# A change to a kernel

A Trainium2 kernel in raw Bass. Each change is traced through the code before it is run; then its result is given, and at the end why.

## The inputs

From the reference program:

~~~python
D_MODEL = 1024
BATCH = 1
SEQ = 256
DEPTH = 1
NSA_HEADS = 8
NSA_KV_GROUPS = 2
NSA_HEAD_DIM = 64
NSA_WIDTH = NSA_HEADS * NSA_HEAD_DIM
NSA_KV_WIDTH = NSA_KV_GROUPS * NSA_HEAD_DIM
CMP_LEN = 32
CMP_STRIDE = 16
CMP_HIDDEN = 256
SEL_BLOCK = 64
SEL_TOPN = 16
WINDOW = 512
Q_BLOCK = 128
ROPE_THETA = 500000.0
ROPE_DIM = NSA_HEAD_DIM // 4
RET_HEADS = 4
RET_QK_DIM = 128
RET_V_DIM = 256
RET_QK_WIDTH = RET_HEADS * RET_QK_DIM
RET_V_WIDTH = RET_HEADS * RET_V_DIM
RET_CHUNK = 128
RET_ROPE_BASE = 10000.0
RMS_EPS = 1e-6
GN_EPS = 1e-6
PROJ_SIZES = (
    NSA_WIDTH,
    NSA_KV_WIDTH,
    NSA_KV_WIDTH,
    NSA_KV_WIDTH,
    NSA_KV_WIDTH,
    NSA_KV_WIDTH,
    NSA_KV_WIDTH,
    NSA_HEADS * 3,
    NSA_WIDTH,
    RET_QK_WIDTH,
    RET_QK_WIDTH,
    RET_V_WIDTH,
    RET_V_WIDTH,
    D_MODEL,
    D_MODEL,
)
PROJ_TOTAL = sum(PROJ_SIZES)
N_MEM = 256
SSD_EXPAND = 2
D_INNER = SSD_EXPAND * D_MODEL
SSD_HEAD_DIM = 64
SSD_HEADS = D_INNER // SSD_HEAD_DIM
def setup_inputs(seed=0):
    out = dict(first_inputs(seed))
    for name, value in second_inputs(seed + 1).items():
        if name != "x":
            out[name + "_2"] = value
    return out
def setup_inputs(seed=0):
    import zlib
    import numpy as np
    out = dict(_drawn_inputs(seed))
    spreads = {}
    factors = {'b_nsa_gate': 3.271,
     'cmp_pe_k': 8.0,
     'cmp_pe_v': 6.053,
     'norm_mix_2': 2.699,
     'conv_b_2': 3.283,
     'ssd_norm_2': 3.26,
     'q_a_norm_2': 8.0,
     'kv_a_norm_2': 6.017,
     'norm_xattn_2': 8.0,
     'norm_mem_2': 8.0,
     'b_router_group_2': 29.56,
     'b_router_expert_2': 34.92,
     'norm_final_2': 7.885,
     'd_skip_2': 3.025,
     'norm_moe_2': 8.0}
    for name, (base, spread) in spreads.items():
        noise = np.random.default_rng([zlib.crc32(name.encode()), seed]).standard_normal(out[name].shape)
        drawn = base * np.exp(spread * noise) if base else spread * noise
        out[name] = jnp.asarray(drawn.astype(out[name].dtype))
    for name, factor in factors.items():
        out[name] = (out[name] * factor).astype(out[name].dtype)
    return out
~~~

## The kernel

This version passes the check below. Parts that the changes do not touch are left out, as marked.

~~~python
import numpy as np
import concourse.bass as bass
from concourse import mybir
from contextlib import ExitStack
P, TT, S, DM = 128, 2, 256, 1024
UW = 2048
NRAW, NSPL = 3, 3
EPS = 1e-6
TWO_PI = 6.283185307179586
PI_PARTS = (6.28125, 1.93500518798828125e-3, 3.019916050561733e-7)
NEXP = 32
TS = 32
NSLOT = 512
NOVER = (NSLOT - 1) // TS + 1
# ... lines 15 to 27 stand in the diff
               ("dt_b", 32), ("a_log", 32), ("d_skip", 32), ("b_rt", 36), ("w2k", 256), ("w2v", 128)):
    SMALL[_n] = (sum(w for _, w in SMALL.values()), _w)
# ... lines 30 to 33 left out
    def add(name, src, rows, cols, nk=4):
# ... lines 35 to 89 left out
def pair_plan():
    pairs = []
    for n in range(NEXP // 2):
        pairs.append(("e", n))
        if n in (3, 4, 5, 7, 9, 11, 13, 14):
            pairs.append(("o", len(pairs) - n - 1))
    return pairs
# ... lines 97 to 187 left out
def program(nc, x_d, mem_d, pos_d, cst_d, sml_d, dec_d, npost_d, nfin_d, w_d, ew_d, out_d):
# ... lines 189 to 191 left out
    NU = len(units)
# ... lines 193 to 196 left out
    PAIRS = pair_plan()
    NT = len(PAIRS)
    PLACE = [n + NEXP // 2 * (kind == "o") for kind, n in PAIRS]
# ... lines 200 to 202 left out
    with ctx:
        base = 16512
        def at(name, off, shape, dt=f32):
            n = 4 if dt != bf16 else 2
            size = n * int(np.prod(shape[1:]))
            assert off + size <= 229344, (name, off + size)
            return nc.alloc_sbuf_tensor_at(name, shape, dt, offset=off)
        KB = 1024
# ... lines 211 to 221 left out
        stat = at("stat", o, [P, 256]); o += KB
        ropt = at("ropt", o, [P, 8, TT * 16]); o += KB
        posi = at("posi", o, [P, TT], i32); o += 32
        A = o
# ... lines 226 to 228 left out
        C = lambda n: sub(CONST, cst, n)
        D = lambda n: sub(SMALL, sml, n)
        ident, tri, stri, ones = C("ident"), C("tri"), C("stri"), C("ones")
        a = A
        xn = at("xn", a, [P, TT, DM])
# ... lines 234 to 313 left out
        memt = at("memt", A + 8 * KB, [P, TT, DM])
        kx = at("kx", A + 16 * KB, [P, 8, S])
        vx = at("vx", A + 24 * KB, [P, TT, DM])
# ... lines 317 to 326 stand in the diff
            return t
# ... lines 328 to 333 stand in the diff
        cnt = small("cnt", [NEXP, P])
        flt = small("flt", [NEXP, P])
        tally = small("tally", [P, 2, NEXP])
        match = at("match", a[0], [P, NOVER, NEXP])
        mval = at("mval", a[0] + 2 * KB, [P, NOVER, NEXP])
        nfin = small("nfin", [P, DM])
# ... lines 340 to 342 left out
        codes = small("codes", [P, NPAIR, 4])
        upto = small("upto", [P, 4, NPAIR + 1])
        which_pair = small("which_pair", [P, 4, NPAIR])
        which_slot = at("which_slot", a[0], [P, 4, P])
        sT = small("sT", [P, 2, S], f32r)
        islot = small("islot", [P, P])
# ... lines 349 to 364 stand in the diff
        RSTD, NMAX, SUMS, RSUM, GF, CMAX, CSUM, CGATE, GATE, MISC = 32, 64, 80, 96, 112, 128, 144, 160, 192, 240
        CW, CB_ = SMALL["conv_w"][0], SMALL["conv_b"][0]
        MAXN = {("S", u): u + 1 for u in range(16)} | {("mS", u): 17 + u for u in range(16)} | {("xS", h): 33 + h for h in range(4)}
        ps = [ctx.enter_context(nc.psum_tensor(f"ps{i}", [P, 512], f32)) for i in range(8)]
        sems = {}
        def sem(name):
            if name not in sems:
                sems[name] = ctx.enter_context(nc.semaphore(name))
            return sems[name]
        raw_loaded = [sem(f"raw_loaded{i}") for i in range(NRAW)]
        hi_ready, lo_ready, weights_used = sem("hi_ready"), sem("lo_ready"), sem("weights_used")
# ... lines 376 to 390 left out
        def halves(v, do, sync, buf, hi, lo, k0, ready):
# ... lines 392 to 395 left out
            for j in range(2):
                b3 = buf[:, j, :].rearrange("p (c s) -> p c s", s=S)
                d = slice(k0 + 2 * j, k0 + 2 * j + 2)
                v.scalar_tensor_tensor(lo[:, d, :], b3, 0.5, hi[:, d, :].bitcast(f32), ALU.mult, ALU.subtract).then_inc(sem(ready), 1)
        MLA_FILL = [n for name in ("xbc1", "xbc2", "xbc3", "xbc4", "xbc5", "gm0", "gm1") for n in UNIT[name]]
        block = ctx.enter_context(nc.Block())
        ring_loaded = [sem(f"ring_loaded{i}") for i in range(NRING)]
        @block.sync
        def _(sp):
            further = {}
            for t in range(TT):
                sp.dma_start(x[:, t, :], x_d[:, t, :]).then_inc(sem(f"x{t}_loaded"), 16)
            sp.dma_start(cst[:, :], cst_d).then_inc(sem("cst_loaded"), 16)
            sp.dma_start(raw[:, 0, :], w_d[0]).then_inc(raw_loaded[0], 16)
            sp.dma_start(sml[:, :], sml_d).then_inc(sem("sml_loaded"), 16)
            sp.dma_start(posi[:, :], pos_d).then_inc(sem("pos_loaded"), 16)
            for n in range(1, NRAW):
                sp.dma_start(raw[:, n, :], w_d[n]).then_inc(raw_loaded[n], 16)
            with sp.Fori(1, NU // NRAW) as i:
                for j in range(NRAW):
                    sp.wait_ge(lo_ready, i * NRAW + (j + 1 - NRAW))
                    sp.dma_start(raw[:, j, :], w_d[bass.ds(i * NRAW + j, 1), :, :].rearrange("u p n -> (u p) n")).then_inc(raw_loaded[j], 16)
            for n in range(NU // NRAW * NRAW, NU):
                sp.wait_ge(lo_ready, n + 1 - NRAW)
                sp.dma_start(raw[:, n % NRAW, :], w_d[n]).then_inc(raw_loaded[n % NRAW], 16)
            sp.wait_ge(weights_used, UNIT["wp1"][-1] + 1)
# ... lines 422 to 432 stand in the diff
                    sp.wait_ge(sem(("first_used", "gu_full", "y_full")[which_part]), held + 1)
                dst = ring[n % NRING]
                if kind == "e":
                    sp.dma_start(dst, ew_d[3 * k + part]).then_inc(ring_loaded[n % NRING], 16)
                    continue
                if part == 0:
                    sp.wait_ge(sem("over_ready"), 1)
                    which = sp.value_load(overi[0:1, 0, k:k + 1], min_val=0, max_val=NEXP - 1)
                    more = sp.value_load(overi[0:1, 1, k:k + 1], min_val=0, max_val=1)
# ... lines 442 to 447 stand in the diff
                pool.wait_ge(hi_ready, value)
                for q in range(4):
                    c = slice(q * UW // 4, (q + 1) * UW // 4)
                    ins = pool.tensor_tensor(wlo[:, j, c], raw[:, j, c], whi[:, j, c].bitcast(f32), ALU.subtract)
                ins.then_inc(lo_ready, 1)
            with pool.Fori(0, NU // NSPL) as i:
                for j in range(NSPL):
                    lo(i * NSPL + (j + 1), j)
# ... lines 456 to 462 stand in the diff
            def hi_upto(last):
                while made[0] <= min(last, NU - 1):
# ... lines 465 to 468 left out
                    act.activation(whi[:, n % NSPL, :], raw[:, n % NRAW, :], ACT.Copy).then_inc(hi_ready, 1)
                    made[0] += 1
            def norm_squares(name, src, dst, tiles=range(TT)):
                for t in tiles:
                    act.activation(dst[:, t, :], src[:, t, :], ACT.Square, accum_out=stat[:, STAT[name] + t:STAT[name] + t + 1]).then_inc(sem("squares_" + name), 1)
            def hi_parts(name, nct, k0, gain=None, c0=0):
                for c in range(c0, nct):
# ... lines 476 to 478 left out
                    act.activation(xhi[:, k0 + c, :], pj(job)[:, c % 2 * S:c % 2 * S + S], ACT.Copy,
                                   scale=1.0 if gain is None else gain[:, c:c + 1]).then_inc(sem("xhi_ready"), 1)
# ... lines 481 to 506 left out
            act.activation(stat[:, 192:240], stat[:, 192:240], ACT.Tanh, scale=0.5).then_inc(sem("gates_tanh"), 1)
# ... lines 508 to 512 left out
            act.activation(xchi[:, :, :, :], xcf[:, :, :, :], ACT.Copy).then_inc(sem("xchi_ready"), 1)
            hi_upto(UNIT["w1v"][1] + 2)
            hi_upto(UNIT["zn"][1] + 2)
            def silu_gate(name, dst, c0):
                for j in range(2):
                    tanh_half((name, j), dst[:, c0 + 2 * j:c0 + 2 * j + 2, :]).then_inc(sem("tanh_" + name), 1)
            silu_gate("zn", znT, 0)
            act.wait_ge(sem("gelu_in"), 1)
            act.activation(hg[:, 2, :], hg[:, 1, :], ACT.Tanh, scale=0.7978845608028654).then_inc(sem("gelu_tanh"), 1)
# ... lines 522 to 526 left out
            def exps(S_, u, p_buf, sums, width0):
                act.wait_ge(sem("max_ready"), MAXN[(S_, u)])
                for t in range(TT):
                    c = slice(0, width0) if t == 0 else slice(width0, width0 + S)
                    k = 2 * (u % 8)
                    ins = act.activation(p_buf[:, c], pj((S_, u))[:, c], ACT.Exp, bias=stat[:, NMAX + k + t:NMAX + k + t + 1],
                                         accum_out=stat[:, sums + k + t:sums + k + t + 1])
# ... lines 534 to 540 left out
                exps("S", u, pr[:, u % 2, :], SUMS, P)
# ... lines 542 to 562 left out
            for t in range(TT):
                if t:
                    act.wait_ge(sem("squares_post"), 2)
                for i in range(2):
                    wait_full(act, (f"wo{i}", t))
                    k = STAT["post"] + 2 * t + i
                    act.activation(pr[:, i, :], pj((f"wo{i}", t))[:, :], ACT.Square, accum_out=stat[:, k:k + 1]).then_inc(sem("squares_post"), 1)
                act.wait_ge(sem("x1_ready"), t + 1)
                act.activation(xn[:, t, :], x[:, t, :], ACT.Square, accum_out=stat[:, STAT["u"] + t:STAT["u"] + t + 1]).then_inc(sem("squares_u"), 1)
            hi_upto(UNIT["wo1"][1] + 2)
            hi_parts("u", 8, 0, D("g_mix"))
            def conv_first(i):
                for j in range(2):
# ... lines 576 to 581 left out
                    for c in range(2):
                        k = 4 * i + 2 * j + c
                        act.activation(cv[:, j, c, :], pj(job)[:, c * S:c * S + S], ACT.Identity,
                                       scale=sml[:, CW + 72 + k:CW + 73 + k], bias=sml[:, CB_ + k:CB_ + k + 1]).then_inc(sem("conv_first"), 1)
# ... lines 586 to 589 left out
            for name, dst, w, junk, stat_, c0 in (("pa", pa, 416, 0, "qa", 32), ("pb", pb, 288, 384, "ck", 0)):
# ... lines 591 to 595 left out
                for t in range(TT):
                    wait_done(act, (name, t))
                    act.activation(qm[:, t, junk:junk + width], dst[:, t, c0:c0 + width], ACT.Square,
                                   accum_out=stat[:, STAT[stat_] + t:STAT[stat_] + t + 1]).then_inc(sem("squares_qa"), 1)
# ... lines 600 to 642 left out
            act.activation(dts[:, 5, 0:32], D("a_log"), ACT.Exp).then_inc(sem("dt_exp"), 1)
# ... lines 644 to 653 left out
            def scan_unit(n, half):
# ... lines 655 to 658 left out
                for j in range(2):
                    if n[0] == "z":
                        wait_full(act, (n, j))
                        act.activation(zt[:, j, 512 * k:512 * k + 512], pj((n, j))[:, :], ACT.Tanh, scale=0.5).then_inc(sem("tanh_z"), 1)
# ... lines 663 to 669 left out
            for i in range(8):
# ... lines 671 to 685 left out
                act.activation(yt[:, 1, :], zt[:, t, 512 * g:512 * g + 512], ACT.Square, accum_out=stat[:, STAT["y"] + i:STAT["y"] + i + 1]).then_inc(sem("squares_y"), 1)
# ... lines 687 to 695 left out
            for t in range(TT):
                hi_upto(UNIT["wp1"][1] + 1 + t)
                wait_done(act, ("wp1", t))
                act.activation(xn[:, t, :], x[:, t, :], ACT.Square, accum_out=stat[:, STAT["h"] + t:STAT["h"] + t + 1]).then_inc(sem("squares_h"), 1)
# ... lines 700 to 714 left out
            def cross_hi(h):
                wait_full(act, ("xO", h))
                act.activation(xhi[:, 8 + 2 * h:10 + 2 * h, :], pj(("xO", h))[:, :].rearrange("p (c s) -> p c s", s=S), ACT.Copy).then_inc(sem("xhi_ready"), 1)
# ... lines 718 to 733 left out
            for t in range(TT):
                wait_done(act, ("xo1", t))
# ... lines 736 to 748 stand in the diff
                act.activation(yhl[:, 0, :], ps[3][:, :], ACT.Copy, scale=w)
                act.activation(yhl[:, 1, :], ps[3][:, :], ACT.Copy, scale=w).then_inc(sem("y_hi_ready"), 1)
            for j in range(NT):
                silu(j)
                if j == 4:
                    act.wait_ge(sem("over_ready"), 1)
                    act.dma_start(nfin[:, :], nfin_d).then_inc(sem("nfin_loaded"), 16)
                if j == 0:
                    copy(("pT", 0), posT[:, :])
# ... lines 758 to 772 stand in the diff
            v = nc.vector
            steps = [0]
            hi_seen = [0]
            def do(ins):
                steps[0] += 1
                ins.then_inc(sem("dve_step"), 1)
            def sync():
                dve.wait_ge(sem("dve_step"), steps[0])
            def col(k, n=1):
                return stat[:, k:k + n]
            def inverse_roots(*items):
                w, m, t = ([col(MISC + k + i) for i in range(len(items))] for k in (6, 8, 10))
                for i, (dst, src, factor) in enumerate(items):
                    do(v.tensor_scalar(w[i], src, factor, EPS, ALU.mult, ALU.add))
                    do(v.tensor_scalar(m[i], src, -0.5 * factor, -0.5 * EPS, ALU.mult, ALU.add))
                sync()
                for i, (dst, _, _) in enumerate(items):
                    do(v.tensor_scalar(dst.bitcast(i32), w[i].bitcast(i32), -0.5, 1597463007.0, ALU.mult, ALU.add))
# ... lines 791 to 800 stand in the diff
                inverse_roots(*((col(k + RSTD + i), col(k + i), 1.0 / width) for i in range(n)))
            def norm_tile(name, src, dst, ready, t):
                dve.wait_ge(sem("squares_" + name), t + 1)
                rstd(name, 1, DM, t)
                k = STAT[name] + RSTD + t
                v.tensor_scalar(dst[:, t, :], src[:, t, :], col(k), None, ALU.mult).then_inc(sem(ready), 1)
# ... lines 807 to 840 left out
            v.tensor_copy(negb[:, :], C("negmask")).then_inc(sem("masks_ready"), 1)
            dve.wait_ge(sem("masks_ready"), 2)
            v.tensor_tensor(C("negmask"), tri, ident, ALU.subtract).then_inc(sem("masks_ready"), 1)
# ... lines 844 to 850 left out
                do(v.tensor_scalar(ang[:, 16 * t:16 * t + 16], C("invf"), col(MISC + t), None, ALU.mult))
# ... lines 852 to 870 left out
            v.tensor_scalar(D("conv_w"), D("conv_w"), 0.5, None, ALU.mult).then_inc(sem("conv_halved"), 1)
            v.tensor_scalar(D("conv_b"), D("conv_b"), 0.5, None, ALU.mult).then_inc(sem("conv_halved"), 1)
# ... lines 873 to 883 left out
            for t in range(TT):
                wait_done(dve, ("kv2", t))
                v.tensor_tensor(col(GATE + 24 * t, 24), nq[:, t, 1280:1304], D("b_gate"), ALU.add).then_inc(sem("gates_in"), 1)
# ... lines 887 to 896 left out
            for kv in range(2):
                pe_ = D("pe_k") if kv == 0 else D("pe_v")
                for j in range(2):
                    for g in range(2):
                        for late in range(2):
                            src = pj(("cT", 0))[64 * g:64 * g + 64, kv * S:kv * S + S].rearrange("p (c r) -> p r c", r=16)[:, j::2, late:late + 15]
                            dst = xcf[64 * j:64 * j + 64, kv, 8 * late:8 * late + 8, 15 * g:15 * g + 15]
# ... lines 904 to 907 left out
            v.tensor_tensor(xclo[:, :, :, :], xcf[:, :, :, :], xchi[:, :, :, :].bitcast(f32), ALU.subtract).then_inc(sem("xclo_ready"), 1)
# ... lines 909 to 944 left out
            v.tensor_tensor(cs[:, :, :], cs[:, :, :], col(CMAX, 16).unsqueeze(2).to_broadcast([P, 16, 15]), ALU.subtract).then_inc(sem("cmp_scores"), 1)
# ... lines 946 to 1005 left out
            def gated_parts(job, gate, k0, full, ready):
# ... lines 1007 to 1012 left out
                v.tensor_tensor(xlo[:, k0:k0 + 2, :], buf, xhi[:, k0:k0 + 2, :].bitcast(f32), ALU.subtract).then_inc(sem(ready), 1)
# ... lines 1014 to 1016 left out
                v.tensor_tensor(pT[:, h % 2, 0:S], pj(("A", h))[:, 0:S], decay[:, h, :], ALU.mult)
                release(v.tensor_tensor(pT[:, h % 2, S:S + P], pj(("A", h))[:, S:S + P], decay[:, h, 0:P], ALU.mult), ("A", h))
# ... lines 1019 to 1198 left out
            def seg_operand(q):
# ... lines 1200 to 1204 left out
                v.tensor_tensor(segR[:, q % 2, :].rearrange("p (h l) -> p h l", l=P), tri.unsqueeze(1).to_broadcast([P, 4, P]),
                                adt[:, t, h0:h0 + 4].unsqueeze(2).to_broadcast([P, 4, P]), ALU.mult).then_inc(sem("segR_ready"), 1)
# ... lines 1207 to 1226 left out
            def y_norm(g):
                dve.wait_ge(sem("squares_y"), 2 * g + 2)
                rstd("y", 2, 512, 2 * g)
                for t in range(TT):
                    d = zt[:, t, 512 * g:512 * g + 512]
                    v.tensor_scalar(d, d, col(STAT["y"] + RSTD + 2 * g + t), None, ALU.mult).then_inc(sem("y_ready"), 1)
            def state_operand(g):
# ... lines 1234 to 1236 left out
                v.tensor_tensor(xd[:, :].rearrange("p (h d) -> p h d", d=64), xtok[:, 0, 512 * g:512 * g + 512].rearrange("p (h d) -> p h d", d=64),
                                weight[:, 8 * g:8 * g + 8].unsqueeze(2).to_broadcast([P, 8, 64]), ALU.mult).then_inc(sem("xd_ready"), 1)
# ... lines 1239 to 1333 left out
            cross_weights(3)
            cross_lo(2)
# ... lines 1336 to 1341 stand in the diff
            release(v.tensor_tensor(R3(0, 36), pj(("rtt", 0))[:, 0:P].rearrange("p (t w) -> p t w", t=TT)[:, :, 0:36],
                                    D("b_rt").unsqueeze(1).to_broadcast([P, TT, 36]), ALU.add), ("rtt", 0))
# ... lines 1344 to 1361 left out
            v.tensor_tensor(rtl[:, 2, 0:8].rearrange("p (t w) -> p t w", t=TT), R3(0, 4), col(G0, 2).unsqueeze(2).to_broadcast([P, TT, 4]), ALU.subtract).then_inc(sem("router_arg"), 1)
# ... lines 1363 to 1375 left out
            v.tensor_tensor(rtl[:, 2, 8:10], col(E2, 2), col(E1, 2), ALU.subtract).then_inc(sem("router_arg"), 1)
            ALL4 = lambda t, w: t.unsqueeze(2).to_broadcast([P, 4, w])
            chosen = stat[:, NMAX + 4:NMAX + 12].rearrange("p (c x) -> p c x", c=2)[:, :, 2:4]
# ... lines 1379 to 1392 stand in the diff
            wait_done(dve, ("ds", 0))
            do(v.tensor_reduce(rank, prod[:, :, :, :].rearrange("p c t e -> p (c t) e"), AX.X, ALU.add))
            sync()
# ... lines 1396 to 1404 stand in the diff
            do(v.tensor_scalar(flt[:, :], cnt[:, :], float(TS), None, ALU.is_gt))
            for q in range(2, NSTEP + 1):
                sync()
                ins = v.scalar_tensor_tensor(flt[:, :], cnt[:, :], float(TS * q), flt[:, :], ALU.is_gt, ALU.add)
# ... lines 1409 to 1415 stand in the diff
            do(v.tensor_tensor(prod[:, :, :, :].rearrange("p c t e -> p (c t) e"), oh[:, :, :, :].rearrange("p c t e -> p (c t) e"),
                               tally[:, 0, :].unsqueeze(1).to_broadcast([P, 4, NEXP]), ALU.mult))
# ... lines 1418 to 1422 left out
            do(v.tensor_tensor(before_, before_, first_slot, ALU.subtract))
            sync()
            do(v.tensor_tensor(before_, before_, spill, ALU.mult))
            sync()
# ... lines 1427 to 1445 stand in the diff
            def owners(j):
                do(v.tensor_scalar(own[:, :], posT[:, :], -2.0 * TS * PLACE[j], C("slot"), ALU.add, ALU.is_equal))
                sync()
                v.tensor_tensor(sT[:, j % 2, :], own[:, 0:S], own[:, S:2 * S], ALU.add).then_inc(sem("owners_ready"), 1)
# ... lines 1450 to 1459 stand in the diff
                do(v.tensor_reduce(col(WG, 2), rtl[:, 2, 0:8].rearrange("p (t w) -> p t w", t=TT), AX.X, ALU.add))
                do(v.tensor_scalar(col(W1, 2), rtl[:, 2, 8:10], 1.0, None, ALU.add))
                do(v.scalar_tensor_tensor(upto[:, :, :], pair_first.unsqueeze(1).to_broadcast([P, 4, NPAIR + 1]), 2.0 * TS,
                                          ALL4(final, NPAIR + 1), ALU.mult, ALU.is_le))
# ... lines 1464 to 1475 left out
                dve.wait_ge(sem("islot_ready"), 1)
                v.tensor_tensor(which_slot[:, :, :], islot[:, :].unsqueeze(1).to_broadcast([P, 4, P]), ALL4(local, P), ALU.is_equal).then_inc(sem("which_ready"), 1)
# ... lines 1478 to 1490 left out
                do(v.tensor_tensor(mval[:, :, :], match[:, :, :], wide(C("iota")[:, 0:NEXP]), ALU.mult))
# ... lines 1492 to 1495 left out
            for j in range(NT):
# ... lines 1497 to 1504 stand in the diff
                    wait_full(dve, ("ws", 0))
                    release(v.tensor_copy(wslot[:, :], pj(("ws", 0))[:, 0:NPAIR]), ("ws", 0))
                    wait_done(dve, ("ws", 0))
# ... lines 1508 to 1526 stand in the diff
            def begin(job):
# ... lines 1528 to 1537 left out
            def parts(n, nk, nc_):
                pe.wait_ge(lo_ready, n + 1)
# ... lines 1540 to 1542 left out
            def tile_wait(after, first, k):
# ... lines 1544 to 1562 left out
            def gemm_unit_fm(name, part, hi, lo, k0=0, kt=8, after=None):
# ... lines 1564 to 1567 left out
                for c in range(nc_ // P):
# ... lines 1569 to 1571 left out
                    for k in range(nk):
                        cc = slice(c * P, c * P + P)
                        o_ = pj(job)[:, c % 2 * S:c % 2 * S + S]
                        tile_wait(after, c == 0, r0 + k)
                        first, last = r0 + k == 0 and c % 2 == 0, r0 + k == kt - 1
# ... lines 1577 to 1741 left out
            for h in range(4):
# ... lines 1743 to 1754 left out
                b, at_ = pj(("R", h)), pT[:, h % 2, :]
# ... lines 1756 to 1791 left out
            for c in range(8):
# ... lines 1793 to 1795 left out
                for k in range(2):
                    o_ = pj(job)[:, c % 2 * S:c % 2 * S + S]
# ... lines 1798 to 1979 left out
            for k in range(8):
                o_ = pj(("rt", 0))[0:36, 0:S]
# ... lines 1982 to 1989 left out
                ins = nc.tensor.transpose(pj(("rtt", 0))[:, 64 * t:64 * t + 36], lgt[:, t * P:t * P + P], ident[0:36, 0:36])
            end(ins, ("rtt", 0))
# ... lines 1992 to 2002 stand in the diff
            mm(b[:, 0:64], before, msum[:, :, :].rearrange("p t e -> p (t e)"), start=True, stop=False, skip_group_check=True)
            end(mm(b[:, 32:64], ones, msum[:, 0, :], start=False, stop=True, skip_group_check=True), ("ds", 0))
            begin(("cn", 0))
            for t in range(TT):
                ins = mm(pj(("cn", 0))[0:32, 0:P], msum[:, t, :], ones, start=t == 0, stop=t == 1)
# ... lines 2008 to 2014 stand in the diff
                ins = mm(pj(("od", 0))[:, 32 * k:32 * k + 32], flt[:, :], m[0:32, 0:32], start=k == 0, stop=k == 1, skip_group_check=True)
            end(ins, ("od", 0))
# ... lines 2017 to 2028 left out
            def unit(j, part, u):
                n = ENTRY[(j, part, u)]
                pe.wait_ge(ring_loaded[n % NRING], 16 * (n // NRING + 1))
                return ring[n % NRING].rearrange("p (k c) -> p k c", k=2 if part == 2 else 4)
            def act_transposed(j):
                pe.wait_ge(sem("gated"), j + 1)
                for f in range(2):
# ... lines 2036 to 2050 stand in the diff
            def down(j):
                wt = [unit(j, 2, u) for u in range(2)]
                pe.wait_ge(sem("aT_ready"), j + 1)
# ... lines 2054 to 2060 stand in the diff
                for b in range(4, 8):
                    pe.wait_ge(bank_done[b], TOTAL[b])
# ... lines 2063 to 2065 left out
            def combine(j):
                pe.wait_ge(sem("owners_ready"), j + 1)
                pe.wait_ge(sem("y_lo_ready"), j + 1)
                for t in range(TT):
                    for h in range(2):
                        ins = mm(ps[4 + 2 * t + h][:, :], sT[:, j % 2, t * P:t * P + P], yhl[:, h, :], start=False, stop=j == NT - 1)
                ins.then_inc(sem("combined"), 1)
            for j in range(NT):
# ... lines 2074 to 2081 stand in the diff
                if j == 1:
                    residual_in()
# ... lines 2084 to 2087 left out
def constants():
# ... lines 2089 to 2091 left out
    def put(name, a):
        o, w = CONST[name]
        c[:, o:o + w] = np.asarray(a, f).reshape(P, w)
# ... lines 2095 to 2106 left out
    ang = tok.astype(f)[:, :, None] * ret_inv
    put("rcos", np.cos(ang.astype(np.float64)))
# ... lines 2109 to 2115 stand in the diff
    return c, dec.astype(f)
def laid_out(inputs):
# ... lines 2118 to 2135 left out
    def put(name, v):
        o, width = SMALL[name]
        s[:, o:o + width] = np.broadcast_to(v, (P, width))
# ... lines 2139 to 2174 left out
~~~

## The check

Each version is built for the chip and then run in the instruction-level simulator with its race detector on. The run must end, and the outputs must be finite and agree with the reference within bounds. A version can fail by a data race, a semaphore race, a deadlock, NaN or inf, wrong values, a read of memory that it has not written, or a refusal by the build. The simulator fills memory that was never written with NaN and refuses most reads of bytes that still belong to an earlier tile.

## Change 1, to the kernel above

~~~diff
--- before.py
+++ after.py
@@ -15,13 +15,13 @@
 NPAIR = (NEXP + NOVER) // 2
 NSTEP = S // TS - 1
 FAR = 1048576.0
-NRING = 18
+NRING = 16
 SCAN_UNITS = ("z0", "z1", "z2", "z3", "gs0", "gs1")
 SCAN_FILL = ((("z1", 0), ("z1", 1)), (("z2", 0),), (("z2", 1), ("z3", 0)), (("z3", 1),), (("gs0", 0),), (("gs0", 1),), (("gs1", 0),), (("gs1", 1),))
 CONST = {}
 SMALL = {}
 for _n, _w in (("ident", 128), ("tri", 128), ("stri", 128), ("ones", 128), ("cmpmask", 30), ("cos", 16), ("sin", 16),
-               ("invf", 16), ("iota", 64), ("rcos", 128), ("rsin", 128), ("negmask", 128), ("slot", 1)):
+               ("invf", 16), ("iota", 64), ("rcos", 128), ("rsin", 128), ("negmask", 128), ("slot", 1), ("first", 24)):
     CONST[_n] = (sum(w for _, w in CONST.values()), _w)
 for _n, _w in (("g_pre", 8), ("g_mix", 8), ("g_xa", 8), ("g_mem", 8), ("g_moe", 8), ("g_ssd", 16), ("g_qa", 3),
                ("g_ckv", 2), ("conv_w", 96), ("conv_b", 24), ("pe_k", 16), ("pe_v", 16), ("b_gate", 24),
@@ -317,10 +317,13 @@
         qx = at("qx", A + 32 * KB, [P, 8, S])
         px = at("px", A + 40 * KB, [P, 2, 512])
         pxT = at("pxT", A + 44 * KB, [P, 2, 512])
-        a = [A + 8 * KB]
+        xnh = at("xnh", A + 8 * KB, [P, TT, DM], f32r)
+        xnl = at("xnl", A + 16 * KB, [P, TT, DM], f32r)
+        outp = at("outp", A + 8 * KB, [P, TT, DM])
+        a = [A + 24 * KB]
         def small(name, shape, dt=f32):
             size = (4 * int(np.prod(shape[1:])) + 31) // 32 * 32
-            if a[0] <= A + 40 * KB < a[0] + size:
+            if a[0] <= A + 56 * KB < a[0] + size:
                 a[0] = A + 80 * KB
             t = at(name, a[0], shape, dt)
             a[0] += size
@@ -328,6 +331,7 @@
         rtl = small("rtl", [P, 8, TT * 36])
         lgt = at("lgt", a[0], [36, S])
         sg = small("sg", [P, 256])
+        yhl = small("yhl", [P, 2, 512], f32r)
         oh = small("oh", [P, 2, TT, NEXP])
         msum = small("msum", [P, TT, NEXP])
         prod = small("prod", [P, 2, TT, NEXP])
@@ -349,16 +353,15 @@
         diag = at("diag", a[0], [P, 4, P])
         own = small("own", [P, 2 * S])
         wslot = small("wslot", [P, NPAIR])
-        hit = small("hit", [P, 4, 2 * TS])
-        pick = small("pick", [P, 2, TT, 2 * TS])
+        hit = small("hit", [P, 4, 2, 2 * TS])
+        pick = small("pick", [P, 2, TT, 4 * TS], f32r)
         posT = small("posT", [P, 2 * S])
-        xw = small("xw", [P, 2, 8, 2 * TS])
+        xw = at("xw", A, [P, 2, 8, 4 * TS])
         ac = small("ac", [2 * TS, 256])
         aT = small("aT", [P, 4 * TS])
-        yhl = small("yhl", [P, 2, 512], f32r)
-        slots = [A + (48 + 8 * i) * KB for i in range(4)]
+        slots = [A + (56 + 8 * i) * KB for i in range(3)]
         slots += [base + 8 * KB * i for i in (1, 2, 0)]
-        slots += [base + 8 * KB * i for i in (4, 7, 5, 8)] + [base + 80 * KB, base + 96 * KB, A + 40 * KB]
+        slots += [base + 8 * KB * i for i in (4, 7, 5, 8)] + [base + 80 * KB, base + 96 * KB]
         slots += [base + 8 * KB * i for i in (3, 6)] + [base + 72 * KB, base + 88 * KB]
         ring = [at(f"ring{i}", o, [P, UW])[:, :] for i, o in enumerate(slots)]
         STAT = {"x": 0, "post": 2, "u": 6, "qa": 8, "ck": 10, "y": 12, "mem": 20, "h": 22, "m": 24, "f": 26}
@@ -422,11 +425,11 @@
             for n, (j, part, u) in enumerate(RING):
                 kind, k = PAIRS[j]
                 k = 2 * k + u
-                if 4 <= n < 7:
-                    sp.wait_ge(lo_ready, NU - 6 + n)
-                if n == 7:
+                if 3 <= n < 6:
+                    sp.wait_ge(lo_ready, NU - 5 + n)
+                if n == 6:
                     sp.wait_ge(weights_used, NU - 1)
-                if n == 14:
+                if n == 12:
                     sp.wait_ge(weights_used, NU)
                 if n >= NRING:
                     held, which_part, _ = RING[n - NRING]
@@ -442,6 +445,10 @@
                     further[k] = (which, more)
                 which, more = further[k]
                 sp.dma_start(dst, ew_d[bass.ds(which * 3 + part, 1), :, :].rearrange("u p n -> (u p) n"), cond=more > 0).then_inc(ring_loaded[n % NRING], 16)
+            for i in range(2):
+                d = slice(512 * i, 512 * i + 512)
+                sp.wait_ge(sem("out_ready"), i + 1)
+                sp.dma_start(out_d[:, 0, d], outp[:, 0, d]).then_inc(sem("out_stored"), 16)
         @block.gpsimd
         def _(pool):
             def lo(value, j):
@@ -456,7 +463,7 @@
             for n in range(NU // NSPL * NSPL, NU):
                 lo(n + 1, n % NSPL)
             pool.wait_ge(sem("mn_ready"), 2)
-            nc.gpsimd.iota(islot[:, :], [[TS, 2], [0, 2], [1, TS]], base=0, channel_multiplier=0, allow_small_or_imprecise_dtypes=True).then_inc(sem("islot_ready"), 1)
+            nc.gpsimd.iota(islot[:, :], [[0, 2], [1, 2 * TS]], base=0, channel_multiplier=0, allow_small_or_imprecise_dtypes=True).then_inc(sem("islot_ready"), 1)
         @block.scalar
         def _(act):
             made = [0]
@@ -736,13 +743,15 @@
                 act.activation(xn[:, t, :], x[:, t, :], ACT.Square, accum_out=stat[:, STAT["m"] + t:STAT["m"] + t + 1]).then_inc(sem("squares_m"), 1)
             hi_upto(UNIT["xo1"][1] + 2)
             hi_parts("m", 8, 0, D("g_moe"))
+            for t in range(TT):
+                act.activation(xnh[:, t, :], xn[:, t, :], ACT.Copy).then_inc(sem("xnh_ready"), 1)
             act.wait_ge(sem("router_arg"), 1)
             act.activation(rtl[:, 2, 0:8], rtl[:, 2, 0:8], ACT.Exp).then_inc(sem("router_exp"), 1)
             act.wait_ge(sem("router_arg"), 2)
             act.activation(rtl[:, 2, 8:10], rtl[:, 2, 8:10], ACT.Exp).then_inc(sem("router_exp"), 1)
             def silu(j):
                 act.wait_ge(sem("gu_full"), j + 1)
-                act.activation(sg[:, :], ps[0][:, 0:256], ACT.Silu).then_inc(sem("silu_ready"), 1)
+                act.activation(sg[0:2 * TS, :], ps[0][0:2 * TS, 0:256], ACT.Silu).then_inc(sem("silu_ready"), 1)
             def y_hi(j):
                 act.wait_ge(sem("y_full"), j + 1)
                 w = wslot[:, PLACE[j]:PLACE[j] + 1]
@@ -758,15 +767,17 @@
                     wait_done(act, ("ws", 0))
                 y_hi(j)
             act.wait_ge(sem("combined"), NT)
-            for t in range(TT):
-                for h in range(2):
-                    k = STAT["f"] + 2 * t + h
-                    act.activation(xn[:, t, 512 * h:512 * h + 512], ps[4 + 2 * t + h][:, :], ACT.Square, accum_out=stat[:, k:k + 1]).then_inc(sem("squares_f"), 1)
-            for t in range(TT):
-                for i in range(2):
-                    d = slice(512 * i, 512 * i + 512)
-                    act.wait_ge(sem("out_ready"), 2 * t + i + 1)
-                    act.dma_start(out_d[:, t, d], xn[:, t, d]).then_inc(sem("out_stored"), 16)
+            junk = (outp[:, 0, 0:512], outp[:, 0, 512:1024], posT[:, :], own[:, :])
+            for k in range(4):
+                if k >= 2:
+                    act.wait_ge(sem("gained"), k - 1)
+                act.activation(junk[k], ps[4 + k][:, :], ACT.Square, accum_out=stat[:, STAT["f"] + k:STAT["f"] + k + 1]).then_inc(sem("squares_f"), 1)
+            act.wait_ge(sem("final_roots"), 1)
+            for i in range(2):
+                d = slice(512 * i, 512 * i + 512)
+                act.activation(outp[:, 1, d], outp[:, 1, d], ACT.Copy, scale=stat[:, STAT["f"] + RSTD + 1:STAT["f"] + RSTD + 2]).then_inc(sem("last_ready"), 1)
+                act.wait_ge(sem("last_ready"), i + 1)
+                act.dma_start(out_d[:, 1, d], outp[:, 1, d]).then_inc(sem("out_stored"), 16)
             act.wait_ge(sem("out_stored"), 64)
         @block.vector
         def _(dve):
@@ -791,10 +802,10 @@
                 sync()
                 for _ in range(3):
                     for i, (dst, _, _) in enumerate(items):
-                        do(v.scalar_tensor_tensor(t[i], dst, m[i], dst, ALU.mult, ALU.mult))
+                        do(v.tensor_scalar(t[i], dst, dst, m[i], ALU.mult, ALU.mult))
                     sync()
                     for i, (dst, _, _) in enumerate(items):
-                        do(v.scalar_tensor_tensor(dst, t[i], 1.5, dst, ALU.add, ALU.mult))
+                        do(v.tensor_scalar(dst, t[i], 1.5, dst, ALU.add, ALU.mult))
                     sync()
             def rstd(name, n, width, extra=0):
                 k = STAT[name] + extra
@@ -1336,6 +1347,9 @@
             cross_lo(3)
             residual("xo", "m", "mn_ready")
             lo_parts("m", 8, 0, D("g_moe"))
+            for t in range(TT):
+                dve.wait_ge(sem("xnh_ready"), t + 1)
+                v.tensor_tensor(xnl[:, t, :], xn[:, t, :], xnh[:, t, :].bitcast(f32), ALU.subtract).then_inc(sem("xnl_ready"), 1)
             R3 = lambda k, w, o=0: rtl[:, k, :].rearrange("p (t w) -> p t w", t=TT)[:, :, o:o + w]
             copy(("rt", 0), lgt[:, :], rows=slice(0, 36), cols=slice(0, S))
             wait_full(dve, ("rtt", 0))
@@ -1379,14 +1393,16 @@
             first_slot, rank, spill, main, final, before_, local = (choice[:, k, :] for k in range(7))
             by_choice = lambda m: m.rearrange("p (c t) -> p c t", c=2)
             do(v.tensor_scalar(by_choice(first_slot), chosen, float(TS), None, ALU.mult))
-            def pick_rows(j, at_):
-                do(v.tensor_tensor(hit[:, :, :], C("iota").unsqueeze(1).to_broadcast([P, 4, 2 * TS]), ALL4(at_, 2 * TS), ALU.is_equal))
-                sync()
-                v.tensor_tensor(pick[:, j % 2, :, :], hit[:, 0:2, :], hit[:, 2:4, :], ALU.add).then_inc(sem("pick_ready"), 1)
-            def rows_out(j):
-                dve.wait_ge(sem("gathered"), j + 1)
-                v.tensor_tensor(xw[:, j % 2, :, :], ps[1][:, :].rearrange("p (k s) -> p k s", k=8),
-                                D("g_moe").unsqueeze(2).to_broadcast([P, 8, 2 * TS]), ALU.mult).then_inc(sem("rows_ready"), 1)
+            def pick_rows(g, at_, n=2):
+                do(v.tensor_tensor(hit[:, :, 0:n, :], C("iota").unsqueeze(1).unsqueeze(1).to_broadcast([P, 4, n, 2 * TS]),
+                                   at_.rearrange("p n c -> p c n").unsqueeze(3).to_broadcast([P, 4, n, 2 * TS]), ALU.is_equal))
+                sync()
+                v.tensor_tensor(pick[:, g % 2, :, :].rearrange("p t (n s) -> p t n s", n=2), hit[:, 0:2, :, :], hit[:, 2:4, :, :], ALU.add).then_inc(sem("pick_ready"), 1)
+            def rows_out(g, half):
+                dve.wait_ge(sem("gathered"), 2 * g + half + 1)
+                k = slice(4 * half, 4 * half + 4)
+                v.tensor_tensor(xw[:, g % 2, k, :], ps[1 + half][:, :].rearrange("p (k s) -> p k s", k=4),
+                                D("g_moe")[:, k].unsqueeze(2).to_broadcast([P, 4, 4 * TS]), ALU.mult).then_inc(sem("rows_ready"), 1)
             wait_full(dve, ("ds", 0))
             release(v.tensor_tensor(prod[:, :, :, :].rearrange("p c t e -> p c (t e)"), oh[:, :, :, :].rearrange("p c t e -> p c (t e)"),
                                     pj(("ds", 0))[:, 0:64].unsqueeze(1).to_broadcast([P, 2, 64]), ALU.mult), ("ds", 0))
@@ -1396,9 +1412,11 @@
             do(v.tensor_tensor(main, rank, first_slot, ALU.add))
             do(v.tensor_scalar(spill, rank, float(TS), None, ALU.is_ge))
             sync()
-            do(v.scalar_tensor_tensor(local, spill, FAR, main, ALU.mult, ALU.add))
-            sync()
-            pick_rows(0, local)
+            do(v.scalar_tensor_tensor(codes[:, 0, :], spill, FAR, main, ALU.mult, ALU.add))
+            sync()
+            do(v.tensor_scalar(codes[:, 1, :], codes[:, 0, :], -2.0 * TS, None, ALU.add))
+            sync()
+            pick_rows(0, codes[:, 0:2, :])
             wait_full(dve, ("cn", 0))
             release(v.tensor_copy(cnt[:, :], pj(("cn", 0))[0:32, 0:P]), ("cn", 0))
             wait_done(dve, ("cn", 0))
@@ -1409,7 +1427,8 @@
                 if q < NSTEP:
                     do(ins)
             ins.then_inc(sem("more_ready"), 1)
-            rows_out(0)
+            rows_out(0, 0)
+            rows_out(0, 1)
             wait_full(dve, ("od", 0))
             release(v.tensor_copy(tally[:, :, :], pj(("od", 0))[:, 0:64].rearrange("p (a e) -> p a e", a=2)), ("od", 0))
             wait_done(dve, ("od", 0))
@@ -1427,19 +1446,16 @@
             do(v.tensor_tensor(final, before_, main, ALU.add))
             sync()
             pair_first = C("iota")[:, 0:NPAIR + 1]
-            do(v.scalar_tensor_tensor(codes[:, :, :], pair_first[:, 0:NPAIR].unsqueeze(2).to_broadcast([P, NPAIR, 4]), -2.0 * TS,
-                                      final.unsqueeze(1).to_broadcast([P, NPAIR, 4]), ALU.mult, ALU.add))
+            do(v.tensor_tensor(codes[:, :, :], final.unsqueeze(1).to_broadcast([P, NPAIR, 4]),
+                               C("first").unsqueeze(2).to_broadcast([P, NPAIR, 4]), ALU.subtract))
             for i in range(4):
                 ins = v.tensor_scalar(diag[:, i, :], ident, choice[:, 4, i:i + 1], None, ALU.mult)
             ins.then_inc(sem("diag_ready"), 1)
             sync()
-            pick_rows(1, codes[:, PLACE[1], :])
+            pick_rows(1, codes[:, 2:4, :])
             def gate(j):
                 dve.wait_ge(sem("silu_ready"), j + 1)
-                for u in range(2):
-                    g = slice(64 * u, 64 * u + TS)
-                    ins = v.tensor_tensor(ac[TS * u:TS * u + TS, :], sg[g, :], ps[0][64 * u + TS:64 * u + 2 * TS, 0:256], ALU.mult)
-                ins.then_inc(sem("gated"), 1)
+                v.tensor_tensor(ac[:, :], sg[0:2 * TS, :], ps[0][2 * TS:4 * TS, 0:256], ALU.mult).then_inc(sem("gated"), 1)
             def act_copy(j):
                 dve.wait_ge(sem("aT_full"), j + 1)
                 v.tensor_copy(aT[:, :], ps[0][:, 256:256 + 4 * TS]).then_inc(sem("aT_ready"), 1)
@@ -1450,10 +1466,9 @@
             def y_lo(j):
                 dve.wait_ge(sem("y_hi_ready"), j + 1)
                 for b in range(2):
-                    for u in range(2):
-                        mine, other = slice(64 * u + TS * b, 64 * u + TS * b + TS), slice(64 * u + TS * (1 - b), 64 * u + TS * (1 - b) + TS)
-                        ins = v.scalar_tensor_tensor(yhl[other, b, :], ps[3][mine, :], wslot[mine, PLACE[j]:PLACE[j] + 1],
-                                                     yhl[mine, b, :].bitcast(f32), ALU.mult, ALU.subtract)
+                    mine, other = slice(2 * TS * b, 2 * TS * b + 2 * TS), slice(2 * TS * (1 - b), 2 * TS * (1 - b) + 2 * TS)
+                    ins = v.scalar_tensor_tensor(yhl[other, b, :], ps[3][mine, :], wslot[mine, PLACE[j]:PLACE[j] + 1],
+                                                 yhl[mine, b, :].bitcast(f32), ALU.mult, ALU.subtract)
                 ins.then_inc(sem("y_lo_ready"), 1)
             def slot_weights():
                 dve.wait_ge(sem("router_exp"), 2)
@@ -1497,8 +1512,8 @@
                 if j:
                     y_lo(j - 1)
                 gate(j)
-                if j + 1 < NT:
-                    rows_out(j + 1)
+                if j + 2 - j % 2 < NT:
+                    rows_out(j // 2 + 1, j % 2)
                 act_copy(j)
                 if j == 0:
                     slot_weights()
@@ -1508,19 +1523,25 @@
                     further()
                     wait_done(dve, ("pT", 0))
                 owners(j)
-                if j + 2 < NT:
-                    pick_rows(j + 2, codes[:, PLACE[j + 2], :])
+                if j % 2 and j + 3 < NT:
+                    pick_rows(j // 2 + 2, codes[:, j + 3:j + 5, :])
             y_lo(NT - 1)
             dve.wait_ge(sem("nfin_loaded"), 16)
+            dve.wait_ge(sem("combined"), NT)
             k = STAT["f"]
-            for t in range(TT):
-                dve.wait_ge(sem("squares_f"), 2 * t + 2)
+            for i in range(2):
+                d = slice(512 * i, 512 * i + 512)
+                v.tensor_tensor(outp[:, 1, d], ps[6 + i][:, :], nfin[:, d], ALU.mult).then_inc(sem("gained"), 1)
+            dve.wait_ge(sem("squares_f"), 4)
+            for t in range(TT):
                 do(v.tensor_tensor(col(k + RSTD + t), col(k + 2 * t), col(k + 2 * t + 1), ALU.add))
-                sync()
-                inverse_roots((col(k + RSTD + t), col(k + RSTD + t), 1.0 / DM))
-                for i in range(2):
-                    d = slice(512 * i, 512 * i + 512)
-                    v.scalar_tensor_tensor(xn[:, t, d], ps[4 + 2 * t + i][:, :], col(k + RSTD + t), nfin[:, d], ALU.mult, ALU.mult).then_inc(sem("out_ready"), 1)
+            sync()
+            inverse_roots(*((col(k + RSTD + t), col(k + RSTD + t), 1.0 / DM) for t in range(TT)))
+            v.tensor_copy(col(k + RSTD + 1), col(k + RSTD + 1)).then_inc(sem("final_roots"), 1)
+            for i in range(2):
+                d = slice(512 * i, 512 * i + 512)
+                ins = v.scalar_tensor_tensor(outp[:, 0, d], ps[4 + i][:, :], col(k + RSTD), nfin[:, d], ALU.mult, ALU.mult)
+                ins.then_inc(sem("out_ready"), 1)
         @block.tensor
         def _(pe):
             mm = nc.tensor.matmul
@@ -1992,11 +2013,16 @@
             pe.wait_ge(sem("pairs_ready"), 1)
             pe.wait_ge(sem("masks_ready"), 3)
             before = C("negmask")
-            def gather(j):
-                pe.wait_ge(sem("pick_ready"), j + 1)
-                for k in range(8):
+            def gather(g, half):
+                pe.wait_ge(sem("pick_ready"), g + 1)
+                if g == half == 0:
+                    pe.wait_ge(sem("xnl_ready"), 2)
+                out = ps[1 + half]
+                for k in range(4 * half, 4 * half + 4):
+                    o_ = out[:, 4 * TS * (k % 4):4 * TS * (k % 4) + 4 * TS]
                     for t in range(TT):
-                        ins = mm(ps[1][:, 2 * TS * k:2 * TS * k + 2 * TS], xn[:, t, k * P:k * P + P], pick[:, j % 2, t, :], start=t == 0, stop=t == 1)
+                        mm(o_, xnh[:, t, k * P:k * P + P], pick[:, g % 2, t, :], start=t == 0, stop=False)
+                        ins = mm(o_, xnl[:, t, k * P:k * P + P], pick[:, g % 2, t, :], start=False, stop=t == 1)
                 ins.then_inc(sem("gathered"), 1)
             begin(("ds", 0))
             b = pj(("ds", 0))
@@ -2008,7 +2034,8 @@
             end(ins, ("cn", 0))
             for b in range(4):
                 pe.wait_ge(bank_done[b], TOTAL[b])
-            gather(0)
+            gather(0, 0)
+            gather(0, 1)
             pe.wait_ge(sem("more_ready"), 1)
             begin(("od", 0))
             for k, m in enumerate((before, ident)):
@@ -2036,15 +2063,16 @@
                     ins = nc.tensor.transpose(ps[0][:, 256 + 2 * TS * f:256 + 2 * TS * f + 2 * TS], ac[:, f * P:f * P + P], ident[0:2 * TS, 0:2 * TS])
                 ins.then_inc(sem("aT_full"), 1)
             def gate_up(j):
-                pe.wait_ge(sem("rows_ready"), j + 1)
                 for part in range(2):
+                    pe.wait_ge(sem("rows_ready"), 2 * (j // 2) + part + 1)
                     wt = [unit(j, part, u) for u in range(2)]
                     for k in range(4):
                         first, last = part == k == 0, part == 1 and k == 3
                         for u in range(2):
                             for h in range(2):
-                                q = TS * (2 * u + h)
-                                ins = mm(ps[0][q:q + TS, 0:256], xw[:, j % 2, 4 * part + k, TS * u:TS * u + TS], wt[u][:, k, 256 * h:256 * h + 256], start=first, stop=last)
+                                q = TS * (2 * h + u)
+                                s = 2 * TS * (j % 2) + TS * u
+                                ins = mm(ps[0][q:q + TS, 0:256], xw[:, j // 2 % 2, 4 * part + k, s:s + TS], wt[u][:, k, 256 * h:256 * h + 256], start=first, stop=last)
                     if part == 0:
                         ins.then_inc(sem("first_used"), 1)
                 ins.then_inc(sem("gu_full"), 1)
@@ -2054,7 +2082,7 @@
                 for k in range(2):
                     for u in range(2):
                         for h in range(2):
-                            q = TS * (2 * u + h)
+                            q = TS * (2 * h + u)
                             ins = mm(ps[3][q:q + TS, :], aT[:, 2 * TS * k + TS * u:2 * TS * k + TS * u + TS], wt[u][:, k, 512 * h:512 * h + 512], start=k == 0, stop=k == 1)
                 ins.then_inc(sem("y_full"), 1)
             def residual_in():
@@ -2074,8 +2102,8 @@
                 gate_up(j)
                 if j == 0:
                     code_rows()
-                if j + 1 < NT:
-                    gather(j + 1)
+                if j + 2 - j % 2 < NT:
+                    gather(j // 2 + 1, j % 2)
                 act_transposed(j)
                 if j == 0:
                     weights_of_slots()
@@ -2109,7 +2137,8 @@
     put("rsin", np.sin(ang.astype(np.float64)))
     put("invf", np.tile(f(10000.0) ** (-np.arange(16, dtype=f) / f(16)), (P, 1)))
     put("iota", np.tile(np.arange(64), (P, 1)))
-    put("slot", p % TS + TS * (p // 64))
+    put("slot", p % (2 * TS))
+    put("first", np.tile([2 * TS * (n + NEXP // 2 * (kind == "o")) for kind, n in pair_plan()], (P, 1)))
     diff = np.arange(S)[None, :] - p[:, None]
     log_g = np.log(1.0 - 2.0 ** (-5.0 - np.arange(4)))
     dec = np.where(diff[:, None, :] >= 0, np.exp(np.maximum(diff, 0)[:, None, :] * log_g[None, :, None]), 0.0) * 128 ** -0.5
~~~

### Trace

1. Hunks in the diff's order.
- `NRING` 18 to 16; `CONST` gains `first`, 24 wide.
- `xnh`, `xnl`, `outp` placed at A+8/A+16 KB; `small` starts at A+24 KB and jumps at A+56 KB.
- `yhl` moves earlier; `hit`, `pick` (f32r) widen; `xw` moves onto A; the slot list changes.
- SP: ring thresholds 3/6/12, and two output DMAs. `islot` iota pattern.
- Act: `xnh` copies, 64-row `silu`, new tail.
- DVE: `inverse_roots`, `xnl`, `pick_rows`, `rows_out`, `codes`, `gate`, `y_lo`, loop conditions, new tail.
- PE: `gather(g, half)` into `ps[1]` and `ps[2]`, `gate_up` and `down` row order, loop condition. Constants `slot`, `first`.

2. Ring slots: 3 + 3 + 4 + 2 + 4 = 16. The raw-backed ones are indices 3 to 5; `NU - 5 + n` at n=3 gives NU-2, what n=4 gave before. Indices 6 to 11 are base+32, 56, 40, 64, 80, 96 KB, under the `NU - 1` wait. Indices 12 to 15 (base+24, 48, 72, 88) fall under `n == 12`, wait NU. Each old guard follows its slot. The reuse wait and `16 * (n // NRING + 1)` follow `NRING`.

3. Does `small` reach the slots at A+56 KB? NOVER=16, NPAIR=24. Sizes in bytes: rtl 2304, sg 1024, yhl 4096, oh 512, msum 256, prod 512, cnt 512, flt 512, tally 256, nfin 4096, codes 384, upto 416, which_pair 384, sT 2048, islot 512, own 2048, wslot 96, hit 2048, pick 2048, posT 2048, ac 1024, aT 512. Sum 27648 of 32768. Lines 340-342 are not printed and would have to add over 5 KB to cause the jump. The overlays fit: match and mval (4 KB) on nfin, which_slot (2 KB) on sT, diag (2 KB) on own. `first` adds 96 bytes to cst; its allocation is not printed.

4. Old tenants of A+8..A+56 KB include memt, kx, vx, qx, px, pxT, these from cross attention. `residual("xo", ...)` follows the xo products that consumed it, and `mn_ready` follows that; `islot` waits `mn_ready` 2. The region A+48..56 was already being filled as a ring slot after wp1, so it was dead earlier.

5. Does `xw` at A destroy live `xn`? Its 2·8·128·4 bytes are exactly the 8 KB of `xn`. Remaining readers are the `m` transposes on PE, the Act `xnh` copies and the DVE `xnl` subtraction. DVE waits `xnh_ready` t+1; `gather(0, 0)` waits `xnl_ready` 2; `rows_out(0, 0)` waits `gathered` 1, behind the transposes on PE. Gathers now read only `xnh` and `xnl`, so nothing reads `xn` afterward.

6. Does `ps[2]` still hold another job? Before `gather(0, 0)` the PE runs `pe.wait_ge(bank_done[b], TOTAL[b])` for banks 0..3. Jobs issued after that (`od`, `pT`, `ws`) cannot count in those totals, or the passing code would hang. Bank 2 is free.

7. Gather groups: for each k, 128 columns; hi t=0 starts, lo t=0, hi t=1, lo t=1 accumulate. The next k's start clears the bank's written bits, as the Trainium skill's PSUM page says, but earlier columns are finished and keep their data. Four times 128 is 512 columns. Both operands are f32r, and their writers produce f32r tiles.

8. Counts with NT=24. Initially gathers (0,0),(0,1). At j=0, 2<24: (1,0). At j=1: (1,1). At j=21, 22<24: (11,1). At j=22 and 23, 24<24 is false. DVE has the same condition; `2 * g + half + 1` matches that order. Picks: 0 and 1 first; j=1 makes 2 from codes 4:6; j=19 makes 11 from 22:24; j=21 stops. PE at j=2 needs `pick_ready` 3, made at the end of DVE's j=1, whose `act_copy(1)` needs only `act_transposed(1)`, already earlier on PE. No cycle appears.

9. Reuse. Gather (g+1, half) follows `gate_up(j)`, which waited `rows_ready` 2g+2, so both banks were drained. `rows_out(g + 1, ...)` writes `xw[(g+1)%2]`, last read by group g-1; `gate(j)` has seen `gu_full` of a group g pair. `pick[1]` rewritten at j=3 was read by gathers (1,0),(1,1); `gathered` 4 was awaited at j=1. While DVE reads one gather bank, PE's next gather is in the other.

10. Codes: PAIRS starts e0, e1, so places 0 and 1: `codes0` is main plus FAR for spills and `codes1` is 64 less. Afterward all 24 rows are `final - 64*PLACE[j]`, indexed by j, matching `codes[:, j + 3:j + 5, :]`. `sync()` stands between writes and reads. The first `pick_rows` operation has three free dimensions; the skill's vector-operand page describes `tensor_tensor` as three 3-D patterns, and partitions are counted separately. Is `local` left unset? `which_slot` compares it with 0..63, while the removed value ran to 511 plus FAR, so the passing code must recompute it in unprinted lines 1464-1475. That remains an inference.

11. Row layout: q = 64h + 32u, so gate rows are 0..63 and up rows 64..127. `ac` row 32u+c equals the slot; `slot` = p % 64 and `islot` = m % 64 agree. `y_lo` puts the residual of half b in the opposite 64 rows; `sT` has the same one-hot in both halves, so hi plus lo add. Column tiles stay at 0/32/64/96. Both SBUF operands of `y_lo` begin at `mine`, the same quadrant.

12. `inverse_roots`: dst·dst·m, then (t+1.5)·dst: the same algebra, with two fp32 pointer scalars or one immediate and one pointer. Syncs are unchanged.

13. Tail. DVE waits `combined` NT and reads banks 6 and 7; Act squares banks 4 and 5 meanwhile, then 6 after `gained` 1 and 7 after `gained` 2. DVE touches 4 and 5 only after `squares_f` 4, which also covers the junk in `outp[:, 0]`. `posT` and `own` were last read before `owners_ready`, upstream of `combined`. Act scales `outp[:, 1]` after `final_roots` and waits `last_ready` before each DMA. SP waits `out_ready` 1 and 2. Four DMAs make 64, the only value waited on.

14. Forecast: no fault follows from the printed lines. The riskiest access is `rows_out` writing `xw` over `xn`; `pe.wait_ge(sem("xnl_ready"), 2)` together with `gathered` closes it. Residual doubt lies in the unprinted allocation and `local` lines. The version should pass.

Verdict before the run: it passes the check (chance of passing: 83 in 100).

### Result

The version passed the check. It also gave the right result on a Trainium2 chip.

## Why change 1 passed

A near version failed with a data race:

~~~text
PsumBankConflict: PSUM bank conflict (core 0): DVE READ(ps6) and the earlier Activation READ(ps6) both use PSUM bank 6, partitions 0-31, and nothing orders them: the earlier instruction is Activation instruction #527 and engine DVE is only synchronized with Activation instructions through #525.
Prior Instruction I-2567 : ACT Activation out=[dt.float32@posT_153_set:[[512, 128], [1, 512]], dt.float32@stat_59_set+28:[[256, 128], [1, 1]]] in=[dt.float32@ps6_set:[[512, 128], [1, 512]], 0, 1, 0] func=ActivationFunctionType.Square  update:S[squares_f]++1
[cut]
~~~

From that version to this one:

~~~diff
--- before.py
+++ after.py
@@ -770,9 +770,10 @@
             junk = (outp[:, 0, 0:512], outp[:, 0, 512:1024], posT[:, :], own[:, :])
             for k in range(4):
+                if k >= 2:
+                    act.wait_ge(sem("gained"), k - 1)
                 act.activation(junk[k], ps[4 + k][:, :], ACT.Square, accum_out=stat[:, STAT["f"] + k:STAT["f"] + k + 1]).then_inc(sem("squares_f"), 1)
             act.wait_ge(sem("final_roots"), 1)
             for i in range(2):
                 d = slice(512 * i, 512 * i + 512)
-                act.wait_ge(sem("gained"), i + 1)
                 act.activation(outp[:, 1, d], outp[:, 1, d], ACT.Copy, scale=stat[:, STAT["f"] + RSTD + 1:STAT["f"] + RSTD + 2]).then_inc(sem("last_ready"), 1)
                 act.wait_ge(sem("last_ready"), i + 1)
@@ -1529,5 +1530,4 @@
             dve.wait_ge(sem("combined"), NT)
             k = STAT["f"]
-            dve.wait_ge(sem("squares_f"), 1)
             for i in range(2):
                 d = slice(512 * i, 512 * i + 512)
@@ -1538,4 +1538,5 @@
             sync()
             inverse_roots(*((col(k + RSTD + t), col(k + RSTD + t), 1.0 / DM) for t in range(TT)))
+            v.tensor_copy(col(k + RSTD + 1), col(k + RSTD + 1)).then_inc(sem("final_roots"), 1)
             for i in range(2):
                 d = slice(512 * i, 512 * i + 512)
~~~

The easiest place to break was the new tail, where Activation and DVE both read PSUM banks 6 and 7. DVE computes `outp[:, 1, d]` from `ps[6 + i]`; Activation squares `ps[4 + k]` for k = 0 to 3. What keeps them apart is `act.wait_ge(sem("gained"), k - 1)` under `if k >= 2`: the square of `ps[6]` waits for the first product, that of `ps[7]` for the second. For `ps[4]` and `ps[5]` the order is reversed by `dve.wait_ge(sem("squares_f"), 4)`.

The near version squared all four banks without that wait, and before its products DVE's only wait on the squares was `dve.wait_ge(sem("squares_f"), 1)`. That covers the k = 0 square, which fits the message: DVE is synchronized through #525, while #527 reads `ps6` into `posT` and writes the `stat` column at +28, that is `STAT["f"]` 26 plus 2, so k = 2. Its `gained` waits came only after the squares, before the final scaling. The repair also adds the `final_roots` increment, which no printed line of the near version makes although Activation waits for it; the message does not concern that.

The message gives the rule: two engines reading one bank on the same partitions need an order. The Trainium skill's PSUM page agrees and includes ScalarE-read with VectorE-read among the colliding pairs. The near version on a chip: not run.

The trace in hindsight. The forecast was right. Step 13 decided it: it pairs each tail bank with the wait that orders it, including `gained` 1 and 2, the very place where the near version failed. Step 14 names `xw` over `xn` as riskiest instead; its closing waits in step 5 are correct.

Step 10 has one false number: "the removed value ran to 511 plus FAR". `first_slot` is `chosen` times 32, so over 32 experts an unspilled `main` reaches 31·32 + 31 = 1023; with a rank up to 255 a spilled one reaches 1247 plus FAR. The conclusion about `local` does not depend on it.

Step 3 (allocation), step 6 (bank totals) and step 10 (`local` recomputed) rested on left-out lines. The pass settles those doubts for this build and inputs, and the chip run agrees.

To carry over. When a change lets two engines read the same PSUM accumulators in an epilogue, treat read against read as needing an order, and for each bank find the semaphore value that covers the exact instruction reading it, not an earlier one of the same loop.
